# A change to a kernel

A Trainium2 kernel in Tile. Each change is traced through the code before it is run; then its result is given, and at the end why.

## The inputs

From the reference program:

~~~python
D_MODEL = 2048
BATCH = 1
SEQ = 256
DEPTH = 2
N_A_LAYERS = DEPTH // 2
N_B_LAYERS = DEPTH - N_A_LAYERS
SSM_EXPAND = 2
D_INNER = SSM_EXPAND * D_MODEL
SSM_HEAD_DIM = 64
SSM_HEADS = D_INNER // SSM_HEAD_DIM
SSM_GROUPS = 8
SSM_HEADS_PER_GROUP = SSM_HEADS // SSM_GROUPS
SSM_STATE = 128
CONV_K = 4
SSD_CHUNK = 256
CONV_DIM = D_INNER + 2 * SSM_GROUPS * SSM_STATE
A_IN_DIM = D_INNER + CONV_DIM + SSM_HEADS
GNORM_GROUPS = SSM_GROUPS
ATT_HEADS = 16
ATT_HEAD_DIM = D_MODEL // ATT_HEADS
ATT_WIDTH = ATT_HEADS * ATT_HEAD_DIM
B_IN_DIM = 2 * ATT_WIDTH
KV_DIM = 2 * ATT_WIDTH
MOBA_BLOCK = 256
MOBA_TOPK = 3
Q_CHUNK = 32
ROPE_THETA = 10000.0
EPS = 1e-5
kernel_name = "yoco_mamba2_moba_hybrid"
_drawn_inputs = setup_inputs
def setup_inputs(seed: int = 0) -> dict:
    key = jax.random.key(seed)
    ks = jax.random.split(key, 20)
    f32 = jnp.float32
    def nrm(k, shape, scale):
        return jax.random.normal(k, shape, f32) * scale
    def gain(k, shape):
        return 1.0 + 0.01 * jax.random.normal(k, shape, f32)
    dt = jnp.exp(jax.random.uniform(ks[5], (N_A_LAYERS, SSM_HEADS), f32)
                 * (math.log(0.1) - math.log(0.001)) + math.log(0.001))
    dt_bias = dt + jnp.log(-jnp.expm1(-dt))
    return {
        "x": jax.random.normal(ks[0], (BATCH, SEQ, D_MODEL), f32),
        "a_norm_g": gain(ks[1], (N_A_LAYERS, D_MODEL)),
        "a_w_in": nrm(ks[2], (N_A_LAYERS, D_MODEL, A_IN_DIM), D_MODEL ** -0.5),
        "a_conv_w": nrm(ks[3], (N_A_LAYERS, CONV_K, CONV_DIM), CONV_K ** -0.5),
        "a_conv_b": nrm(ks[4], (N_A_LAYERS, CONV_DIM), 0.01),
        "a_dt_bias": dt_bias,
        "a_A_log": jnp.log(jax.random.uniform(ks[6], (N_A_LAYERS, SSM_HEADS), f32, 1.0, 16.0)),
        "a_D": 1.0 + 0.1 * jax.random.normal(ks[7], (N_A_LAYERS, SSM_HEADS), f32),
        "a_gnorm_g": gain(ks[8], (N_A_LAYERS, D_INNER)),
        "a_w_out": nrm(ks[9], (N_A_LAYERS, D_INNER, D_MODEL), D_INNER ** -0.5),
        "kv_norm_g": gain(ks[10], (D_MODEL,)),
        "w_kv": nrm(ks[11], (D_MODEL, KV_DIM), D_MODEL ** -0.5),
        "b_norm_g": gain(ks[12], (N_B_LAYERS, D_MODEL)),
        "b_w_in": nrm(ks[13], (N_B_LAYERS, D_MODEL, B_IN_DIM), D_MODEL ** -0.5),
        "b_w_out": nrm(ks[14], (N_B_LAYERS, ATT_WIDTH, D_MODEL), ATT_WIDTH ** -0.5),
        "final_norm_g": gain(ks[15], (D_MODEL,)),
    }
def setup_inputs(seed=0):
    import zlib
    import numpy as np
    out = dict(_drawn_inputs(seed))
    spreads = {}
    factors = {'a_norm_g': 5.022,
     'a_conv_b': 5.757,
     'a_gnorm_g': 7.993,
     'kv_norm_g': 8.0,
     'b_norm_g': 8.0,
     'final_norm_g': 166.176,
     'a_D': 12.813}
    for name, (base, spread) in spreads.items():
        noise = np.random.default_rng([zlib.crc32(name.encode()), seed]).standard_normal(out[name].shape)
        drawn = base * np.exp(spread * noise) if base else spread * noise
        out[name] = __import__('jax').numpy.asarray(drawn.astype(out[name].dtype))
    for name, factor in factors.items():
        out[name] = (out[name] * factor).astype(out[name].dtype)
    return out
~~~

## The kernel

This version passes the check below. Parts that the changes do not touch are left out, as marked.

~~~python
import math
from contextlib import ExitStack
import concourse.bass as bass
import concourse.tile as tile
from concourse import mybir
from concourse._compat import with_exitstack
from concourse.masks import make_identity
F32 = mybir.dt.float32
F32R = mybir.dt.float32r
I32 = mybir.dt.int32
AF = mybir.ActivationFunctionType
OP = mybir.AluOpType
P = 128
L = 256
D = 2048
DI = 4096
CONV = 6144
NIN = 10304
G = 8
NH = 16
NEG = -1.0e30
EPS = 1e-5
RAW_BUFS = 4
HI_BUFS = 5
LOOK = 3
MAIN_BANKS = 4
LAG = 1500.0
MARGIN = 750.0
MARGIN_PE = 3000.0
ORDER = "B0 d0 C0 x0 z0 x1 z1 z3 x2 B1 z2 x3 o0 o1 C1 x4 o2 z4 x5 z5 o3 x6 z6 o10 x7 o11 o12 o21 z7 o23 o13 o22 o20 p0 p1 p2 p3".split()
LOAD = 4700.0
WRITE = 5000.0
READ = 7000.0
CALM = 7000.0
STREAM = "z7"
LULL = 1500.0
CROSS = 180.0
class Slots:
    def __init__(self, pool, sizes, banks=None):
        self.pool, self.banks, self.held = pool, banks, {}
        self.shape = {t: shape for t, (shape, _) in sizes.items()}
        self.idle = {t: list(range(n)) for t, (_, n) in sizes.items()}
    def free(self, tag):
        return len(self.idle[tag])
    def make(self, tag, i):
        return self.pool.tile(self.shape[tag], F32, name=tag, tag=f"{tag}{i}", bufs=1)
    def take(self, tag):
        assert self.idle[tag], tag
        i = self.idle[tag].pop(0)
        t = self.make(tag, i)
        self.held[t.tensor.name, t.offset] = tag, i
        if self.banks is not None:
            self.banks.add(t.tensor.name)
        return t
    def give(self, key):
        tag, i = self.held.pop(key)
        self.idle[tag].append(i)
class Parts(Slots):
    def __init__(self, pool, tag, place, shape, n):
        super().__init__(pool, {tag: (shape, n)})
        self.place, self.n, self.tile = place, n, None
    def make(self, tag, i):
        if self.tile is None:
            rows, *cols = self.shape[tag]
            self.tile = self.pool.tile([rows, self.n, *cols], F32, name=tag, tag=self.place)
        return self.tile[:, i]
class Clock:
    def __init__(self):
        self.writes, self.reads, self.last, self.banks = {}, {}, 0.0, set()
    def part(self, a):
        if a.tensor.name in self.banks:
            return a.tensor.name, 0, 0
        row = a.ap[0][0]
        first = a.offset % row if row else a.offset
        return a.tensor.name, first, first + sum(step * (n - 1) for step, n in a.ap[1:])
    def after(self, log, part, engine):
        name, lo, hi = part
        return max([end + (engine.latency if by is engine else CROSS) for x, y, end, by in log.get(name, ())
                    if x <= hi and y >= lo], default=0.0)
    def put(self, log, part, end, engine):
        name, lo, hi = part
        log[name] = [e for e in log.get(name, ()) if e[0] < lo or e[1] > hi][-7:] + [(lo, hi, end, engine)]
class Paced:
    def __init__(self, clock, engine, cost, latency):
        self.clock, self.engine, self.cost, self.latency, self.ns = clock, engine, cost, latency, 0.0
    def __getattr__(self, name):
        call = getattr(self.engine, name)
        def run(out, *args, **kw):
            c = self.clock
            ins = [c.part(a) for a in (*args, *kw.values()) if isinstance(a, bass.AP)]
            to = c.part(out)
            start = max([self.ns, c.after(c.writes, to, self), c.after(c.reads, to, self)]
                        + [c.after(c.writes, i, self) for i in ins])
            self.ns = c.last = start + self.cost(name, out, args, kw)
            c.put(c.writes, to, self.ns, self)
            for i in ins:
                c.put(c.reads, i, self.ns, self)
            return call(out, *args, **kw)
        return run
class Side:
    def __init__(self, clock, engines):
        self.gens, self.clock, self.engines = [], clock, engines
    def add(self, gen, ready=None):
        self.gens.append([gen, ready, self.clock.last])
    def advance(self, entry):
        gen, ready, _ = entry
        if ready is not None and not ready():
            return 0
        before = [e.ns for e in self.engines]
        at = 0.0
        try:
# ... lines 112 to 114 left out
        except StopIteration:
            self.gens.remove(entry)
        entry[2] = max([entry[2], at] + [e.ns for e, b in zip(self.engines, before) if e.ns > b])
        return 1
    def some(self, most):
        PE = self.engines[0]
        for entry in list(self.gens):
            if most <= 0 or any(e.ns > PE.ns + LAG for e in self.engines):
                return
            if entry[2] <= PE.ns - (MARGIN_PE if getattr(entry[1], "pe", False) else MARGIN):
                most -= self.advance(entry)
    def step(self):
        return sum([self.advance(entry) for entry in list(self.gens)])
@with_exitstack
def trunk_kernel(ctx: ExitStack, tc: tile.TileContext, x, xT, params, heads, a_w_in, a_w_dt, a_w_out, w_kv, b_w_in,
# ... lines 130 to 132 left out
    def is_ap(v):
        return isinstance(v, bass.AP)
    def pe_cost(name, out, args, kw):
        n = math.prod(out.shape[1:])
        if name == "transpose":
            return n / 1.2
        if kw["rhs"].dtype == F32R:
            return n / 2.4 + 13.5
        return 4 * n / 2.4 * (0.56 if out.shape[0] == 64 else 1.02)
    def act_cost(name, out, args, kw):
        fixed = 50.0 if args[0].tensor.name in clock.banks else 93.0
        return math.prod(out.shape[1:]) / 1.2 + fixed + 94.0 * sum(
            is_ap(kw.get(k)) for k in ("scale", "bias", "accum_out"))
    def dve_cost(name, out, args, kw):
        n = max(math.prod(a.shape[1:]) for a in (out, *filter(is_ap, args)))
        scalars = {"tensor_scalar": args[1:3], "scalar_tensor_tensor": args[1:2]}.get(name, ())
        return n / 0.96 + 69.0 + 60.0 * sum(map(is_ap, scalars))
    PE = Paced(clock, nc.tensor, pe_cost, 0.0)
    ACT = Paced(clock, nc.scalar, act_cost, 143.0)
    DVE = Paced(clock, nc.vector, dve_cost, 127.0)
    POOL, SP = nc.gpsimd, nc.sync
    def dram(t, offset, ap):
        return bass.AP(tensor=t.tensor, offset=t.offset + offset, ap=ap)
    const = ctx.enter_context(tc.tile_pool(name="const", bufs=1))
    big = ctx.enter_context(tc.tile_pool(name="big", bufs=1))
    wts = ctx.enter_context(tc.tile_pool(name="wts", bufs=RAW_BUFS))
    hbm = ctx.enter_context(tc.tile_pool(name="hbm", bufs=1, space=bass.MemoryType.DRAM))
    psum = ctx.enter_context(tc.tile_pool(name="psum", bufs=1, space=bass.MemoryType.PSUM))
    scratch = ExitStack()
    work = scratch.enter_context(tc.tile_pool(name="ssd", bufs=2, reuse_waits="tile"))
    S = [Slots(work, {"T": ([P, 512], 2), "u": ([P, 4, L], 1), "xs": ([P, 4, L], 4), "xd": ([P, 2, 512], 1),
# ... lines 164 to 166 left out
    B = {}
    ctx.enter_context(tc.manual_schedule())
    side = Side(clock, [PE, ACT, DVE])
    def of(tag):
        return next(s for s in (banks, S[0], spare) if tag in s.shape)
    def can(*tags):
        def ready():
            return all(of(t).free(t) >= tags.count(t) for t in tags)
        ready.pe = "s" in tags
        return ready
    def take(tag):
        return of(tag).take(tag)
    freed = []
    def give(*tiles):
        for t in tiles:
            key = t.tensor.name, t.offset
            freed.append((next(s for s in (banks, S[0], spare) if key in s.held), key, clock.last))
    def settle(until):
        for f in [f for f in freed if f[2] <= until]:
            f[0].give(f[1])
            freed.remove(f)
    def force(until):
        settle(math.inf)
        hurry[0] = True
        while not until():
            assert side.step(), "side work waits for itself"
            settle(math.inf)
        hurry[0] = False
    def some(most):
        settle(PE.ns - MARGIN)
        side.some(most)
    def copied(t, begin=0.0, issue=700.0):
        copies[0] = max(PE.ns, copies[0], begin) + issue
        clock.put(clock.writes, clock.part(t), copies[0] + READ, POOL)
        return copies[0] + READ
    hurry = [False]
    quiet = [0.0]
    def lull(more=0.0):
        return hurry[0] or PE.ns >= quiet[0] + more
    def begun_now(begin=0.0):
        quiet[0] = max(PE.ns, quiet[0], begin) + LULL
    def make_room(tag):
        force(can(tag))
    blocks = []
    def block(w, n, ks, operand, form, evac, key):
        blocks.append(dict(w=w, n=n, ks=ks, operand=operand, form=form, evac=evac, key=key))
    units = []
    def lay_out():
        for b in blocks:
            ks = b["ks"][::16 if b["form"] == "dt" else 2]
            if b["form"] == "rows":
                units.extend([(b, k, None) for k in ks[:3]] + [(b, k, j) for j in (0, 1) for k in ks[3:]])
            else:
                units.extend((b, k, None) for k in ks)
        def late(first, n, m):
            i = next(i for i, u in enumerate(units) if u[0] is first)
            p, q = units[i:i + n], units[i + n:i + 2 * n]
            units[i:i + 2 * n] = p[:n - m] + q[:n - m] + p[n - m:] + q[n - m:]
        units[:17] = [units[i] for i in (0, 9, 1, 10, *range(2, 8), 11, 12, 13, 8, *range(14, 17))]
        late(blocks[n_out], 4, 2)
        late(blocks[n_fin], 8, 2)
    RAW, HI, LO = {}, {}, {}
    loads, copies, ended = [0.0], [0.0], {}
    def load(u):
        if u >= len(units) or units[u][2] == 1:
            return
        b, k, _ = units[u]
        if b["form"] == "dt":
            t = wts.tile([P, 16, 64], F32, name="raw_dt", tag="raw")
            SP.dma_start(t.rearrange("p k c -> p (k c)"), b["w"])
        else:
            t = RAW.get(u)
            if t is None:
                t = wts.tile([P, 2, 512], F32, name="raw", tag="raw")
                SP.dma_start(t.rearrange("p i c -> p (i c)"), b["w"][b["n"], k // 2])
        RAW[u] = t
        loads[0] = max(loads[0] + 1200.0, DVE.ns)
        clock.put(clock.writes, clock.part(t), loads[0] + LOAD, SP)
    def split(u):
        b, k, j = units[u]
        if j == 1:
            HI[u], LO[u] = HI.pop(("kept", k)), LO.pop(("kept", k))
            return lambda: None
        t = RAW.pop(u)
        if b["form"] == "dt":
            HI[u] = big.tile([P, 16, P], F32R, name="dtp", tag="y6")
            hi, lo = HI[u][:, :, :64], HI[u][:, :, 64:]
        else:
            hi = wts.tile([P, 2, 512], F32R, name="hi", tag="hi", bufs=HI_BUFS)
            lo = wts.tile([P, 2, 512], F32R, name="lo", tag="lo", bufs=HI_BUFS)
            HI[u], LO[u] = hi, lo
        if j == 0:
            HI["kept", k], LO["kept", k] = hi, lo
        ACT.ns = max(ACT.ns, ended.get(u - HI_BUFS, 0.0))
        if not u:
            def part(i):
                if i == 0:
                    DVE.tensor_copy(hi[:, i, :], t[:, i, :])
                else:
                    ACT.activation(hi[:, i, :], t[:, i, :], AF.Copy)
                yield
                DVE.tensor_sub(lo[:, i, :], t[:, i, :], hi[:, i, :].bitcast(F32))
            return part
        ACT.activation(hi, t, AF.Copy)
        return lambda: DVE.tensor_sub(lo, t, hi.bitcast(F32))
    accs, held = {}, []
    def bank(name):
        t = psum.tile([P, 512], F32, name=name, tag="mm", bufs=MAIN_BANKS)
        clock.banks.add(t.tensor.name)
        return t
    def products(u):
        b, k, row = units[u]
        acc = accs.setdefault(id(b), {})
        if b["form"] == "dt":
            ps, w = bank("ps_dt"), HI.pop(u)
            for i in range(16):
                PE.matmul(ps, lhsT=w[:, i, :], rhs=b["operand"](i), start=i == 0, stop=i == 15)
            b["evac"](ps)
            some(4)
            return
        hi, lo, k0, k1 = HI.pop(u), LO.pop(u), b["ks"][0], b["ks"][-1]
        last = k + 1 == k1
        rows = (0, 1) if row is None else (row,)
        if u < 8:
            x = [b["operand"](k + i) for i in range(2)]
            order = (0, 2, 1, 4, 3, 5) if u == 0 else range(6)
            for j in rows:
                if k == k0:
                    acc[j] = bank("ps")
            for n, (low, w, i) in enumerate([(0, hi, 0), (0, hi, 1), (L, hi, 0), (L, hi, 1), (0, lo, 0), (0, lo, 1)][o]
                                            for o in order):
                for j in rows:
                    PE.matmul(acc[j], lhsT=x[i][:, low + j * P:low + (j + 1) * P], rhs=w[:, i, :],
                              start=k == k0 and n == 0, stop=False)
            for _ in range(1 if u < 4 else 2):
                next(prep)
            return
        for j in rows:
            if k == k0:
                acc[j] = bank("ps")
            for i in range(2):
                xo = b["operand"](k + i)
                first, end = k + i == k0, k + i == k1
                xh, xl = xo[:, j * P:(j + 1) * P], xo[:, L + j * P:L + (j + 1) * P]
                PE.matmul(acc[j], lhsT=xh, rhs=hi[:, i, :], start=first, stop=False)
                PE.matmul(acc[j], lhsT=xl, rhs=hi[:, i, :], start=False, stop=False)
                PE.matmul(acc[j], lhsT=xh, rhs=lo[:, i, :], start=False, stop=end)
                if not end:
                    some(2)
            if last and u == 9:
                held.append((acc[j], j))
            elif last:
                b["evac"](acc[j], j)
            if u == 8:
                next(prep)
            some(2)
    turned = [0]
    def turn(ps, t, rows=None):
        if rows is not None:
            ACT.activation(ps, ps, AF.Copy, scale=rows[:, t:t + 1])
        if t == 0:
            make_room("U")
            st["U"] = take("U")
            turned[0] += 1
            st["D"] = hbm.tile([L, 512], F32, name="turned", tag=f"D{turned[0] % 2}")
        make_room("T")
        T, U, D = take("T"), st["U"], st["D"]
        DVE.transpose(T.rearrange("p (q j l) -> p q j l", q=4, j=4), ps.rearrange("p (j q l) -> p q j l", q=4, j=4))
        SP.dma_start(D[t * P:(t + 1) * P, :], T)
        written = DVE.ns + WRITE
        freed.append((S[0], (T.tensor.name, T.offset), written))
        if t:
            for q in range(4):
                src = bass.AP(tensor=D.tensor, offset=D.offset + q * P, ap=[[512, 32], [32 * 512, 8], [1, P]])
                POOL.dma_start(U[32 * q:32 * q + 32].rearrange("p (b c) -> p b c", b=8), src)
            begun_now(written)
            return U, copied(U, written, 4 * 600.0)
        return U, None
    def by_channel(U):
        return U.rearrange("p (b j l) -> p j b l", b=8, j=4)
    def in_32s(a):
        return a.rearrange("p j (b l) -> p j b l", l=32)
    xt = [big.tile([P, 8, L], F32, name=f"xt{t}", tag=f"y{4 + t}") for t in range(2)]
    xv = x[0].rearrange("(t p) d -> p t d", p=P)
    x01 = big.tile([P, 528], F32, name="x01", tag="y1")
    g_a = x01[:, 0:16]
    def load_x(k, n):
        c = 16 + L * k
        to = x01[:, c if k else 0:c + L] if k < 2 else xt[k // 8][:, k % 8:k % 8 + n, :].rearrange("p k l -> p (k l)")
        SP.dma_start(to, xT[:, c if k else 0:c + n * L])
    def x_pair(k):
        return x01[:, 16:] if k == 0 else xt[k // 8][:, k % 8:k % 8 + 2, :].rearrange("p k l -> p (k l)")
    RAW[0] = wts.tile([P, 2, 512], F32, name="raw", tag="raw")
    for i in range(2):
        load_x(i, 1)
        nc.scalar.dma_start(RAW[0][:, i, :], a_w_in[16, 0][:, i * 512:(i + 1) * 512])
    ident = const.tile([P, P], F32, name="ident")
    make_identity(nc, ident)
    par = const.tile([P, 336], F32, name="par")
    dta = const.tile([64, 2], F32, name="dta")
    tri = const.tile([P, 384], F32, name="tri", tag="c0")
    POOL.memset(tri, 1.0)
    for c in (0, 256):
        POOL.affine_select(out=tri[:, c:c + P], in_=tri[:, c:c + P], compare_op=OP.is_ge, fill=0.0, base=0,
                           pattern=[[1, P]], channel_multiplier=-1)
    def rsqrt(t, count, whole=False):
        v, h, y, a = (t[:, i, :] for i in range(4))
        DVE.tensor_scalar(v, v, 1.0 / count, EPS, op0=OP.mult, op1=OP.add)
        if DVE.ns > PE.ns and not whole:
            yield
        DVE.tensor_scalar(y.bitcast(I32), v.bitcast(I32), 1, None, op0=OP.logical_shift_right)
        DVE.tensor_scalar(h, v, -0.5, None, op0=OP.mult)
        if DVE.ns > PE.ns and not whole:
            yield
        DVE.tensor_scalar(y.bitcast(I32), y.bitcast(I32), -1, 0x5F3759DF, op0=OP.mult, op1=OP.add)
        if DVE.ns > PE.ns and not whole:
            yield
        for _ in range(3):
            DVE.tensor_mul(a, y, y)
            if DVE.ns > PE.ns and not whole:
                yield
            DVE.tensor_mul(a, a, h)
            if DVE.ns > PE.ns and not whole:
                yield
            DVE.scalar_tensor_tensor(y, a, 1.5, y, op0=OP.add, op1=OP.mult)
            if DVE.ns > PE.ns and not whole:
                yield
    def root(t, count):
        v, h, y, a = (t[:, i, :] for i in range(4))
        DVE.tensor_scalar(v, v, 1.0 / count, EPS, op0=OP.mult, op1=OP.add)
        ACT.activation(h, v, AF.Sqrt)
        DVE.reciprocal(y, h)
        DVE.tensor_mul(a, y, y)
        DVE.tensor_mul(a, a, v)
        DVE.tensor_scalar(a, a, -0.5, 1.5, op0=OP.mult, op1=OP.add)
        DVE.tensor_mul(y, y, a)
    ones = const.tile([P, 2], F32, name="ones")
    DVE.memset(ones[:, 0:1], 1.0)
    ACT.activation(ones[:, 1:2], ones[:, 0:1], AF.Sqrt)
    ss = const.tile([P, 2, 4], F32, name="ss")
    early = big.tile([P, 2, 1024], F32, name="early", tag="y0")
    DVE.memset(early[:, 0, 512:512 + P], 1.0)
    warm = take("s")
    def warm_up():
        w = early[:, 0, 512:512 + P]
        PE.matmul(warm.rearrange("p (a c) -> p a c", a=4), lhsT=w, rhs=w[:, None, :].to_broadcast([P, 4, P]),
                  start=True, stop=True)
    warm_up()
    warm_up()
    nt = const.tile([P, 4, 2], F32, name="r0")
    r0 = nt[:, 2, :]
    r0h = const.tile([P, 2], F32, name="r0h")
    def squares(h):
        total, s = early[:, 0, :512], early[:, 1, h % 2 * 512:(h % 2 + 1) * 512]
        v = x_pair(2 * h)
        ACT.activation(s if h else total, v, AF.Square)
        if h:
            DVE.tensor_add(total, total, s)
    def first_norm():
        p = take("s")
        for t in range(2):
            for i in range(2):
                PE.matmul(p[:, t:t + 1], lhsT=early[:, 0, i * L + t * P:i * L + (t + 1) * P], rhs=ones[:, 0:1],
                          start=i == 0, stop=i == 1)
        DVE.tensor_copy(nt[:, 0, :], p[:, 0:2])
        give(p)
        root(nt, D)
        DVE.tensor_scalar(r0h, r0, 0.5, None, op0=OP.mult)
    cbias, cw = par[:, 0:48], par[:, 112:304]
    g_gn, g_kv, g_b, Dv = par[:, 48:80], par[:, 80:96], par[:, 96:112], par[:, 304:336]
    negA = const.tile([64, 1], F32, name="negA")
    def parameters():
        ACT.activation(negA, dta[:, 1:2], AF.Exp)
        DVE.tensor_scalar(negA, negA, -1.0, None, op0=OP.mult)
    def operand(dst, v, gain):
        ACT.activation(dst[:, :L], v, AF.Copy, scale=gain)
        DVE.scalar_tensor_tensor(dst[:, L:], v, gain, dst[:, :L].bitcast(F32), op0=OP.mult, op1=OP.subtract)
    def operands(dst, v, n=L):
        ACT.activation(dst[:, :, :n], v, AF.Copy)
        DVE.tensor_sub(dst[:, :, n:], v, dst[:, :, :n].bitcast(F32))
    hT = big.tile([P, 16, 2 * L], F32R, name="hT", tag="op")
# ... lines 448 to 450 left out
    def h_gen():
        for k in range(16):
            operand(hT[:, k, :], x_pair(k // 2 * 2)[:, k % 2 * L:(k % 2 + 1) * L], g_a[:, k:k + 1])
            st["h", k] = True
            yield
    def dt_evac(ps):
        w = big.tile([P, 5, L], F32, name="dtw", tag="y7")
# ... lines 458 to 467 left out
        give(p)
        DVE.tensor_scalar(v, v, dta[:, 0:1], None, op0=OP.add)
        side.add(dt_gen(w))
    def dt_gen(w):
# ... lines 472 to 476 left out
        DVE.tensor_scalar(m, e, 2.0, None, op0=OP.add)
# ... lines 478 to 486 left out
        DVE.scalar_tensor_tensor(m, m, 1.0, s, op0=OP.add, op1=OP.mult)
        DVE.tensor_scalar(e, u, 0.0, None, op0=OP.max)
        dt = s2
        DVE.scalar_tensor_tensor(dt, m, 2.0, e, op0=OP.mult, op1=OP.add)
        yield
        a, b = m, e
        DVE.tensor_scalar(b, dt, negA, None, op0=OP.mult)
# ... lines 494 to 496 left out
        AC = hbm.tile([64, L], F32, name="AC")
# ... lines 498 to 501 left out
        DVE.tensor_copy(b[0:64, :], dt)
        yield DVE.ns + 3000.0
        yield can("s")
        p = take("s")[:, :L].rearrange("p (t c) -> p t c", t=2)
# ... lines 506 to 508 left out
        dal = const.tile([P, 2, P], F32, name="dal", tag="c1")
# ... lines 510 to 512 left out
    def conv_gen(U, there, c, key, group=None):
# ... lines 514 to 531 left out
        DVE.scalar_tensor_tensor(v, u, 1.0, v, op0=OP.add, op1=OP.mult)
# ... lines 533 to 537 left out
        U = u.rearrange("p j l -> p (j l)")
# ... lines 539 to 541 left out
        X = hbm.tile([P, 1024], F32, name="turned_x", tag=f"X{group % 2}")
        SP.dma_start(X, U)
        written = DVE.ns + WRITE
        for b in range(4):
            src = bass.AP(tensor=X.tensor, offset=X.offset + b * L, ap=[[1024, 32], [32 * 1024, 4], [1, L]])
            POOL.dma_start(U[32 * b:32 * b + 32].rearrange("p (a c) -> p a c", a=4), src)
        yield copied(U, written, 4 * 600.0)
        yield lambda: "dal" in st and can("xd")()
        xd = take("xd")
        for t in range(2):
# ... lines 552 to 557 left out
    def conv_evac(c, key, group=None):
        def evac(ps, t):
            U, there = turn(ps, t, r0)
            if t:
                side.add(conv_gen(U, there, c, key, group))
        return evac
    def cb_gen(q):
        B, C = st.pop(("B", q)), st.pop(("C", q))
        yield max(when["B", q], when["C", q])
        for j in range(4):
            yield can("s", "cb")
# ... lines 569 to 576 left out
    def c_evac(q):
        base = conv_evac(40 + 4 * q, ("C", q))
        def evac(ps, t):
            base(ps, t)
            if t:
                side.add(cb_gen(q), lambda: ("B", q) in st and ("C", q) in st)
        return evac
    def em_gen(g, j):
        c = 4 * g + j
        E = take("em")
        AC = st["AC"]
        R = bass.AP(tensor=AC.tensor, offset=AC.offset + 2 * c * L, ap=[[0, P], [L, 2], [1, L]])
# ... lines 589 to 600 left out
        st["em", g, j], when["em", g, j] = E, clock.last
        st["ems", g] = st.get(("ems", g), 0) + 1
        if st["ems", g] == 4:
            give(st["cb", g])
    def y_gen(g):
        yield lambda: ("xd", g) in st and st.get(("ems", g)) == 4
        yield max(when["xd", g], *(when["em", g, j] for j in range(4)))
        yield can("s", "s")
        xd, y = st["xd", g], st["xs", g]
        Q = []
        for i in (0, 2):
            q = take("s").rearrange("p (j l) -> p j l", j=2)
            Q.append(q)
            for j in (i, i + 1):
                E = st.pop(("em", g, j))
# ... lines 616 to 640 left out
    def norm_gen(g):
        y = st.pop(("y", g))
        if g == 4:
            yield lambda: st.get(("n", 3)) == 4
        if g > 4:
            yield lambda: ("done", "o13" if g == 7 else "o3") in st
        s = big.tile([P, 4, L], F32, name="squares", tag=f"y{g % 5}")
        ACT.activation(s, y, AF.Square)
# ... lines 649 to 661 left out
        R = s[:, 0, :]
# ... lines 663 to 670 left out
        yn[g] = big.tile([P, 4, 2 * L], F32R, name=f"yn{g}", tag=f"y{g % 5}")
# ... lines 672 to 676 left out
    def z_gen(U, there, g):
        yield there
        if g in (1, 3):
            yield lambda: g == 1 or st.get(("n", 1)) == 4
            z = big.tile([P, 1024], F32, name=f"z{g}", tag="y4")
        else:
            yield can("z")
            z = take("z")
        ACT.activation(z, U, AF.Tanh)
        yield
        DVE.scalar_tensor_tensor(z, z, 1.0, U, op0=OP.add, op1=OP.mult)
        give(U)
        st["z", g] = z
    def z_evac(g):
        def evac(ps, t):
            U, there = turn(ps, t, r0h)
            if t:
                side.add(z_gen(U, there, g))
        return evac
    def x_evac(g):
        base = conv_evac(4 * g, ("xs", g), g)
        def evac(ps, t):
            base(ps, t)
            if not t:
                return
            for j in range(4):
                side.add(em_gen(g, j), lambda: "AC" in st and can("em")() and lull())
            side.add(y_gen(g))
            side.add(norm_gen(g), lambda: st.get(("n", g)) == 4)
        return evac
    def h_op(k):
        return hT[:, k, :]
    def open_b():
        force(lambda: not side.gens)
        scratch.close()
        p = scratch.enter_context(tc.tile_pool(name="att", bufs=2, reuse_waits="tile"))
        B["p"] = p
        S[0] = Slots(p, {"T": ([P, 512], 2), "U": ([P, 1024], 3), "q": ([P, 2, L], 2),
                         "Es": ([P, 2, 384], 2), "m": ([P, 16], 2), "PT": ([P, 2, 384], 1)})
        B["x1T"] = [p.tile([P, 8, L], F32, name=f"x1T{i}", tag=f"V{i}", bufs=1) for i in range(2)]
        cs = p.tile([P, 2, L], F32, name="cs", bufs=1)
        POOL.dma_start(cs, rope_cs)
        B["cs"] = cs
        negm = const.tile([P, L], F32, name="negm", tag="c1")
        POOL.memset(negm, 0.0)
        POOL.affine_select(out=negm[:, P:], in_=negm[:, P:], compare_op=OP.is_ge, fill=NEG, base=0,
                           pattern=[[-1, P]], channel_multiplier=1)
        B["negm"] = negm
    def x1_load(t):
        for n in range(4):
            yield lambda: lull(LULL) and ("o", n) in st and can("T")()
            x1, w, c = B["x1"][t], take("T"), slice(n * 512, (n + 1) * 512)
            POOL.dma_start(w, xv[:, t, c])
            begun_now()
            yield copied(w)
            DVE.tensor_add(x1[:, c], x1[:, c], w)
            give(w)
            st["x1", t] = n
# ... lines 735 to 754 left out
    def x1_turned(n):
        x1, c = B["x1"], slice(n * 512, (n + 1) * 512)
        yield can("U")
        W = take("U")
        X = hbm.tile([L, 512], F32, name="turned_x1", tag=f"X1{n % 2}")
        for t in range(2):
            T = W[:, t * 512:(t + 1) * 512]
            DVE.transpose(T.rearrange("p (q j l) -> p q j l", q=4, j=4),
                          x1[t][:, c].rearrange("p (j q l) -> p q j l", q=4, j=4))
            SP.dma_start(X[t * P:(t + 1) * P, :], T)
        written = DVE.ns + WRITE
        freed.append((S[0], (W.tensor.name, W.offset), written))
        U = B["x1T"][0][:, n * 4:n * 4 + 4, :].rearrange("p k l -> p (k l)")
# ... lines 768 to 787 left out
    def out_evac(n, first, last):
        def evac(ps, t):
            if "x1" not in B:
                B["x1"] = [big.tile([P, D], F32, name=f"x1{i}", tag=f"y{7 - i}") for i in range(2)]
            v = B["x1"][t][:, n * 512:(n + 1) * 512]
            if first:
# ... lines 794 to 796 left out
                return
            if last and st.get(("x1", t), -1) < n:
                force(lambda: st.get(("x1", t), -1) >= n)
            DVE.tensor_add(v, ps, v)
            if t == 0 or not last:
                return
            if n == 0:
                B["kvop"] = big.tile([P, 16, 2 * L], F32R, name="kvop", tag="op")
            side.add(x1_gen(n) if n > 1 else x1_turned(n))
            if n == 3:
                side.add(r1_gen())
                B["K"] = [big.tile([P, 8, L], F32, name=f"K{i}", tag=f"y{4 + i}") for i in range(2)]
        return evac
    def r1_gen():
        yield lambda: all(("squares", n, t) in st for n in range(4) for t in range(2))
        p = B["p"]
        r1 = p.tile([P, 4, 2], F32, name="r1", bufs=1)
# ... lines 814 to 817 left out
        r1h = p.tile([P, 2], F32, name="r1h", bufs=1)
        DVE.tensor_scalar(r1h, r1, 0.5, None, op0=OP.mult)
        B["r1h"] = r1h
        yield can("s")
        R = take("s")[:, :L]
# ... lines 823 to 825 left out
        rB = const.tile([P, L], F32, name="rB", tag="c0")
# ... lines 827 to 829 left out
        csr = p.tile([P, 2, L], F32, name="csr", bufs=1)
        DVE.tensor_mul(csr, B["cs"], rB[:, None, :].to_broadcast([P, 2, L]))
        B["csr"] = csr
        bop = [big.tile([P, 4, 2 * L], F32R, name=f"bop{i}", tag=f"y{i}") for i in range(4)]
        B["bop"] = bop
        for k in range(0, 16, 2):
            yield PE.ns + CALM
            i = k % 8 // 4 * 4
            w = by_channel(B["x1T"][0][:, i:i + 4, :].rearrange("p k l -> p (k l)")) if k < 8 else in_32s(B["x1T"][1][:, i:i + 4, :])
            w = w[:, k % 4:k % 4 + 2]
            for e in range(2):
# ... lines 841 to 845 left out
        B["V"] = [p.tile([P, 2, 1024], F32, name=f"V{i}", tag=f"V{i}", bufs=1) for i in range(2)]
# ... lines 847 to 849 left out
    for name in ORDER:
# ... lines 851 to 854 left out
        elif kind in "BCxz":
            col = {"B": 16, "C": 18, "x": 8, "z": 0}[kind] + i
            evac = {"B": lambda q: conv_evac(32 + 4 * q, ("B", q)), "C": c_evac, "x": x_evac, "z": z_evac}[kind](i)
            block(a_w_in, col, range(16), h_op, "x", evac, "h")
        else:
            n = i % 10
            ks = range(8 * (i // 10), 8 * (i // 10) + 8) if kind == "o" else range(24, 32)
            if name == "p0":
                n_out = len(blocks)
            block(a_w_out, n, ks, lambda k: yn[k // 4][:, k % 4, :], "x", out_evac(n, i < 10 and kind == "o", kind == "p"), "yn")
    def rope(dst, u, cs):
        tmp = take("T")
        t, dst = in_32s(tmp.rearrange("p (h l) -> p h l", h=2)), in_32s(dst)
        cos, sin = (in_32s(cs[:, i:i + 1, :]).to_broadcast([P, 2, 8, 32]) for i in range(2))
        DVE.tensor_mul(t[0:64], u[64:128], sin[64:128])
        DVE.tensor_mul(t[64:128], u[0:64], sin[0:64])
        DVE.tensor_mul(dst, u, cos)
        DVE.tensor_add(dst, dst, t)
        give(tmp)
    class Half:
        def __init__(self, U, i, left):
            self.U, self.heads, self.left = U, by_channel(U)[:, 2 * i:2 * i + 2], left
        def read(self):
            self.left[0] -= 1
            if not self.left[0]:
                give(self.U)
    def two(U):
        left = [2]
        return [Half(U, i, left) for i in range(2)]
    def k_evac(n):
        def gen(half, there, h):
            yield there
            yield can("T")
            rope(B["K"][h // 8][:, h % 8:h % 8 + 2, :], half.heads, B["csr"])
            half.read()
            st["k", h] = True
        def evac(ps, t):
            U, there = turn(ps, t)
            if t:
                for i, half in enumerate(two(U)):
                    side.add(gen(half, there, 4 * n + 2 * i), lambda: "csr" in B)
        return evac
    def v_evac(n):
        def evac(ps, t):
            if "V" not in B:
                force(lambda: "V" in B)
            ACT.activation(B["V"][n // 2][:, t, n % 2 * 512:(n % 2 + 1) * 512], ps, AF.Copy,
                           scale=B["r1h"][:, t:t + 1])
            if n == 3 and t:
                B["oop"] = big.tile([P, 16, 2 * L], F32R, name="oop", tag="op")
        return evac
    scale = float(P) ** -0.5
    def att_gen(half, there, h0):
# ... lines 908 to 910 left out
        q = take("q")
        rope(q, half.heads, B["cs"])
        half.read()
        yield lambda: ("k", h0) in st and can("Es", "m")()
        E, m = take("Es"), take("m")
        Kh = [B["K"][h0 // 8][:, h0 % 8 + e, :] for e in range(2)]
        Vh = [B["V"][h0 // 8][:, :, (h0 % 8 + e) * P:(h0 % 8 + e + 1) * P] for e in range(2)]
        for e in range(2):
# ... lines 919 to 924 left out
            yield
            DVE.tensor_tensor_reduce(E[:, e, 0:128], Sc[:, 0:128], negm[:, P:], 1.0, NEG, OP.add, OP.max,
                                     m[:, 2 * e:2 * e + 1])
            DVE.tensor_tensor_reduce(E[:, e, 128:384], Sc[:, 128:384], negm, 1.0, NEG, OP.add, OP.max,
                                     m[:, 2 * e + 1:2 * e + 2])
            give(Sc)
# ... lines 931 to 944 left out
        W = take("PT")
        DVE.transpose(W.rearrange("p e l -> p (e l)").rearrange("p (b k l) -> p k b l", b=4, k=6),
                      E.rearrange("p e (k b l) -> p (e k) b l", k=3, b=4))
        X = hbm.tile([P, 768], F32, name="turned_E", tag=f"E{h0 // 2 % 2}")
        SP.dma_start(X, W.rearrange("p e l -> p (e l)"))
        written = DVE.ns + WRITE
        freed.append((S[0], (W.tensor.name, W.offset), written))
        for b in range(4):
# ... lines 953 to 973 left out
        gate = st.pop(("gate", h0))
        DVE.tensor_mul(gate.heads, in_32s(o), gate.heads)
        give(o)
        yield
        operands(in_32s(B["oop"][:, h0:h0 + 2, :]), gate.heads, 8)
        gate.read()
        st["op", h0] = st["op", h0 + 1] = True
    def q_evac(n):
        def evac(ps, t):
            U, there = turn(ps, t)
            if t:
                for i, half in enumerate(two(U)):
                    side.add(att_gen(half, there, 4 * n + 2 * i))
        return evac
    def gate_gen(U, there, n):
        yield there
        for c in (slice(0, 512), slice(512, 1024)):
            yield can("T")
            th = take("T")
            ACT.activation(th, U[:, c], AF.Tanh, scale=0.5)
            yield
            DVE.scalar_tensor_tensor(U[:, c], th, 1.0, U[:, c], op0=OP.add, op1=OP.mult)
            give(th)
        for i, half in enumerate(two(U)):
            st["gate", 4 * n + 2 * i] = half
    def zb_evac(n):
        def evac(ps, t):
            U, there = turn(ps, t)
            if t:
                side.add(gate_gen(U, there, n))
        return evac
    def b_op(k):
        return B["bop"][k // 4][:, k % 4, :]
# ... lines 1007 to 1010 left out
    for kind, n in ("z0", "q0", "q1", "q2", "z1", "q3", "z2", "z3"):
        n = int(n)
        if kind == "q":
            block(b_w_in, n, range(16), b_op, "x", q_evac(n), "b")
        else:
            block(b_w_in, 4 + n, range(16), b_op, "x", zb_evac(n), "b")
    def fin_add(n, t, ps):
        v = B["x1"][t][:, n * 512:(n + 1) * 512]
        DVE.tensor_add(v, ps, v)
        make_room("T")
        s = take("T")
        ACT.activation(s, v, AF.Square, accum_out=ss[:, t, n:n + 1])
        give(s)
        return v
    def fin_evac(n):
        def evac(ps, t):
            if n == 1 and t == 0:
                ACT.activation(ones[:, 1:2], ones[:, 0:1], AF.Sqrt)
            if n == 0 and t == 0:
                B["gf"] = big.tile([P, D], F32, name="gf", tag="y0")
                POOL.dma_start(B["gf"], dram(final_norm_g, 0, [[0, P], [1, D]]))
            v = fin_add(n, t, ps)
            DVE.tensor_mul(v, v, B["gf"][:, n * 512:(n + 1) * 512])
        return evac
    def fin_part():
        p = B["p"].tile([P, 2], F32, name="part", bufs=1)
        DVE.tensor_reduce(p, ss[:, :, 0:3], axis=mybir.AxisListType.X, op=OP.add)
        DVE.tensor_scalar(p, p, 1.0 / D, EPS, op0=OP.mult, op1=OP.add)
        B["part"] = p
    def last_evac(ps, t):
        if t == 0:
            fin_part()
        o, gf = B["x1"][t], B["gf"]
        v, v2 = o[:, 1536:1792], o[:, 1792:]
        DVE.tensor_add(v, ps[:, :256], v)
        DVE.tensor_add(v2, ps[:, 256:], v2)
        make_room("T")
        sq, w = take("T"), B["p"].tile([P, 7], F32, name="sfin", bufs=2)
        s, s2, b, m, h, y, a = (w[:, i:i + 1] for i in range(7))
        ACT.activation(sq[:, :256], v, AF.Square, accum_out=s)
        DVE.scalar_tensor_tensor(sq[:, 256:], v2, 1.0, v2, op0=OP.mult, op1=OP.mult, accum_out=s2)
        give(sq)
        DVE.scalar_tensor_tensor(b, s2, 1.0 / D, B["part"][:, t:t + 1], op0=OP.mult, op1=OP.add)
        ACT.activation(y, s, AF.Sqrt, bias=b, scale=1.0 / D)
        DVE.scalar_tensor_tensor(m, s, 1.0 / D, b, op0=OP.mult, op1=OP.add)
        DVE.tensor_scalar(h, m, -0.5, None, op0=OP.mult)
        DVE.reciprocal(y, y)
        DVE.scalar_tensor_tensor(a, y, h, y, op0=OP.mult, op1=OP.mult)
        DVE.scalar_tensor_tensor(y, a, 1.5, y, op0=OP.add, op1=OP.mult)
        for engine, c, e in ((DVE, 0, 256), (ACT, 256, 1024), (DVE, 1024, 1536), (None, 1536, 2048)):
            if engine is ACT:
                ACT.activation(o[:, c:e], o[:, c:e], AF.Copy, scale=y)
            elif engine is DVE:
                DVE.tensor_scalar(o[:, c:e], o[:, c:e], y, None, op0=OP.mult)
            else:
                DVE.scalar_tensor_tensor(o[:, c:e], o[:, c:e], y, gf[:, c:e], op0=OP.mult, op1=OP.mult)
            SP.dma_start(dram(out, t * P * D + c, [[D, P], [1, e - c]]), o[:, c:e])
    n_fin = len(blocks)
    for n in range(4):
        block(b_w_out, n, range(16), lambda k: B["oop"][:, k, :], "rows" if n == 3 else "x",
              last_evac if n == 3 else fin_evac(n), "op")
    names = {id(blocks[i]): name for i, name in names.items()}
    lay_out()
    first_p = next(i for i, u in enumerate(units) if u[0] is blocks[n_out])
    prep = h_gen()
    load(0)
    load(1)
    load_x(2, 2)
    load(2)
    load_x(4, 2)
    load(3)
    part = split(0)
    for i in range(2):
        half = part(i)
        for step in (half, prep) if i == 0 else (prep, half):
            next(step)
        next(half, None)
    banks.give((warm.tensor.name, warm.offset))
    load(4)
    load_x(6, 2)
    begun = 1
    for u in range(len(units)):
        while begun <= min(u + (1 if u < 4 else 2 if u < 8 else LOOK), len(units) - 1):
            split(begun)()
            load(begun + RAW_BUFS)
            if begun < 5:
                load_x(6 + 2 * begun, 2)
            if begun == 5:
                SP.dma_start(par, params)
                SP.dma_start(dta, heads)
            begun += 1
        for h in {3: (0,), 4: (1,), 5: (2,), 6: (3,), 7: (4,), 9: (5,), 10: (6, 7)}.get(u, ()):
            squares(h)
        if u == 11:
            first_norm()
            for ps, j in held:
                blocks[0]["evac"](ps, j)
            parameters()
        if u == 12:
            DVE.tensor_scalar(par[:, 0:48], par[:, 0:48], 0.5, None, op0=OP.mult)
            DVE.tensor_scalar(cw, cw, 0.5, None, op0=OP.mult)
        b, k, _ = units[u]
        need = b["key"], k + (15 if b["form"] == "dt" else 1)
        if need not in st:
            force(lambda: need in st)
        if u == first_p + 4:
            open_b()
        products(u)
        ended[u] = PE.ns
        if k + 2 > b["ks"][-1]:
            st["done", names.get(id(b))] = True
    scratch.close()
_OUTS = [((1, 256, 2048), 'float32')]
def _rope_table():
    import numpy as _np
    f = _np.float32
    inv = f(10000.0) ** (-_np.arange(0, 128, 2, dtype=f) / f(128))
    ang = _np.arange(256, dtype=f)[:, None] * inv[None, :]
    cos, sin = _np.cos(ang).T, _np.sin(ang).T
    return _np.ascontiguousarray(_np.stack([_np.concatenate([cos, cos]), _np.concatenate([sin, -sin])], axis=1),
                                 dtype=f)
def _laid_out(inputs):
    import numpy as _np
    def tiles(w):
        k, n = w.shape
        return w.reshape(k // 256, 2, 128, n // 512, 512).transpose(3, 0, 2, 1, 4).reshape(n // 512, k // 256, 128, 1024)
    def channels(v):
        return v.reshape(-1, 128).T
    i = {n: _np.asarray(a) for n, a in inputs.items()}
    w = i["a_w_in"][0]
    first = w.shape[1] - 64
    dt = w[:, first:].reshape(16, 128, 64).transpose(1, 0, 2).reshape(128, 1024)
    conv = _np.concatenate([channels(i["a_conv_w"][0][t]) for t in range(4)], axis=1)
    d = _np.repeat(i["a_D"][0].reshape(32, 2), 64, axis=1).T
    params = _np.concatenate([channels(i["a_conv_b"]), channels(i["a_gnorm_g"]),
                              channels(i["kv_norm_g"]), channels(i["b_norm_g"]), conv, d], axis=1)
    heads = _np.stack([i["a_dt_bias"][0], i["a_A_log"][0]], axis=1)
    xt = _np.concatenate([channels(i["a_norm_g"]), i["x"][0].T.reshape(16, 128, 256).transpose(1, 0, 2).reshape(128, 4096)], axis=1)
    return [("x", i["x"]), ("xT", xt), ("params", params), ("heads", heads), ("a_w_in", tiles(w[:, :first])), ("a_w_dt", dt),
            ("a_w_out", tiles(i["a_w_out"][0])), ("w_kv", tiles(i["w_kv"])), ("b_w_in", tiles(i["b_w_in"][0])),
            ("b_w_out", tiles(i["b_w_out"][0])), ("final_norm_g", i["final_norm_g"]), ("rope_cs", _rope_table())]
def kernel(**inputs):
    import numpy as _np
    import concourse.bacc as _bacc
    import concourse.tile as _tile
    from concourse import mybir as _mybir
    from concourse.bass_utils import run_bass_kernel_spmd as _run
    nc = _bacc.Bacc("TRN2", target_bir_lowering=False, num_devices=1)
    arrays, args = {}, []
    named = [(n, _np.ascontiguousarray(a)) for n, a in _laid_out(inputs)]
    for name, a in named:
        arrays[f"in_{name}_dram"] = a
        args.append(nc.dram_tensor(f"in_{name}_dram", a.shape, _mybir.dt.from_np(a.dtype), kind="ExternalInput").ap())
    for i, (shape, dtype) in enumerate(_OUTS):
        dt = _mybir.dt.from_np(_np.dtype(dtype))
        args.append(nc.dram_tensor(f"out_{i}_dram", shape, dt, kind="ExternalOutput").ap())
    with _tile.TileContext(nc) as tc:
        trunk_kernel(tc, *args)
    r = _run(nc, [arrays], core_ids=[0])
    got = tuple(r.results[0][f"out_{i}_dram"] for i in range(len(_OUTS)))
    return got[0]
~~~

## The check

Each version is built for the chip and then run in the instruction-level simulator with its race detector on. The run must end, and the outputs must be finite and agree with the reference within bounds. A version can fail by a data race, a semaphore race, a deadlock, NaN or inf, wrong values, a read of memory that it has not written, or a refusal by the build. The simulator fills memory that was never written with NaN and refuses most reads of bytes that still belong to an earlier tile. Tile gives a tile its slot at its first write; tiles of one tag take their slots in the order in which the code first writes them, while other ready work may be reordered; a deadlock over slots is found when the kernel is built.

## Change 1, to the kernel above

~~~diff
--- before.py
+++ after.py
@@ -20,7 +20,7 @@
 NH = 16
 NEG = -1.0e30
 EPS = 1e-5
-RAW_BUFS = 4
+RAW_BUFS = 9
 HI_BUFS = 5
 LOOK = 3
 MAIN_BANKS = 4
@@ -227,20 +227,22 @@
         late(blocks[n_fin], 8, 2)
     RAW, HI, LO = {}, {}, {}
     loads, copies, ended = [0.0], [0.0], {}
+    def slot(u):
+        return u % RAW_BUFS
     def load(u):
         if u >= len(units) or units[u][2] == 1:
             return
         b, k, _ = units[u]
         if b["form"] == "dt":
-            t = wts.tile([P, 16, 64], F32, name="raw_dt", tag="raw")
+            t = wts.tile([P, 16, 64], F32, name="raw_dt", tag=f"raw{slot(u)}", bufs=1)
             SP.dma_start(t.rearrange("p k c -> p (k c)"), b["w"])
         else:
             t = RAW.get(u)
             if t is None:
-                t = wts.tile([P, 2, 512], F32, name="raw", tag="raw")
+                t = wts.tile([P, 2, 512], F32, name="raw", tag=f"raw{slot(u)}", bufs=1)
                 SP.dma_start(t.rearrange("p i c -> p (i c)"), b["w"][b["n"], k // 2])
         RAW[u] = t
-        loads[0] = max(loads[0] + 1200.0, DVE.ns)
+        loads[0] = max(loads[0] + 1200.0, ended.get(u - RAW_BUFS, 0.0))
         clock.put(clock.writes, clock.part(t), loads[0] + LOAD, SP)
     def split(u):
         b, k, j = units[u]
@@ -253,7 +255,7 @@
             hi, lo = HI[u][:, :, :64], HI[u][:, :, 64:]
         else:
             hi = wts.tile([P, 2, 512], F32R, name="hi", tag="hi", bufs=HI_BUFS)
-            lo = wts.tile([P, 2, 512], F32R, name="lo", tag="lo", bufs=HI_BUFS)
+            lo = wts.tile([P, 2, 512], F32R, name="lo", tag=f"raw{slot(u)}", bufs=1)
             HI[u], LO[u] = hi, lo
         if j == 0:
             HI["kept", k], LO["kept", k] = hi, lo
@@ -356,7 +358,7 @@
         SP.dma_start(to, xT[:, c if k else 0:c + n * L])
     def x_pair(k):
         return x01[:, 16:] if k == 0 else xt[k // 8][:, k % 8:k % 8 + 2, :].rearrange("p k l -> p (k l)")
-    RAW[0] = wts.tile([P, 2, 512], F32, name="raw", tag="raw")
+    RAW[0] = wts.tile([P, 2, 512], F32, name="raw", tag="raw0", bufs=1)
     for i in range(2):
         load_x(i, 1)
         nc.scalar.dma_start(RAW[0][:, i, :], a_w_in[16, 0][:, i * 512:(i + 1) * 512])
@@ -1077,8 +1079,14 @@
     load(1)
     load_x(2, 2)
     load(2)
+    load(3)
     load_x(4, 2)
-    load(3)
+    for u in range(4, RAW_BUFS):
+        load(u)
+        if u < 9:
+            load_x(2 * u - 2, 2)
+    SP.dma_start(par, params)
+    SP.dma_start(dta, heads)
     part = split(0)
     for i in range(2):
         half = part(i)
@@ -1086,18 +1094,10 @@
             next(step)
         next(half, None)
     banks.give((warm.tensor.name, warm.offset))
-    load(4)
-    load_x(6, 2)
     begun = 1
     for u in range(len(units)):
         while begun <= min(u + (1 if u < 4 else 2 if u < 8 else LOOK), len(units) - 1):
             split(begun)()
-            load(begun + RAW_BUFS)
-            if begun < 5:
-                load_x(6 + 2 * begun, 2)
-            if begun == 5:
-                SP.dma_start(par, params)
-                SP.dma_start(dta, heads)
             begun += 1
         for h in {3: (0,), 4: (1,), 5: (2,), 6: (3,), 7: (4,), 9: (5,), 10: (6, 7)}.get(u, ()):
             squares(h)
@@ -1117,6 +1117,7 @@
             open_b()
         products(u)
         ended[u] = PE.ns
+        load(u + RAW_BUFS)
         if k + 2 > b["ks"][-1]:
             st["done", names.get(id(b))] = True
     scratch.close()
~~~

### Trace

1. Hunks in order.
 - `RAW_BUFS` goes from 4 to 9.
 - `slot(u)` is new and returns `u % RAW_BUFS`. In `load`, both raw tiles change from the shared tag `"raw"` to `f"raw{slot(u)}"` with `bufs=1`. The pacing estimate now uses `ended.get(u - RAW_BUFS, 0.0)`.
 - In `split`, `lo` moves from tag `"lo"` with five slots to `f"raw{slot(u)}"` with `bufs=1`. `hi` keeps tag `"hi"` with five slots.
 - `RAW[0]` gets tag `"raw0"`.
 - Nine raw loads, the `load_x` calls and the `par`/`dta` loads are all issued before the first split.
 - The loads inside the `begun` loop are removed, and `load(u + RAW_BUFS)` is added after `products(u)`.
 PSUM tags and explicit semaphores are untouched.

2. Space. One tile `[P, 2, 512]` of four-byte elements takes 4096 bytes per partition. Before: 4 raw + 5 hi + 5 lo = 14 tiles, 56 KiB. After: 9 `raw0`..`raw8` + 5 hi = 14 tiles, 56 KiB. `raw_dt` `[P, 16, 64]` is also 4096 bytes, so the tag sizes do not grow. The sum is unchanged.

3. Coverage of loads. Before the loop: `load(0)`, `load(1)`, `load(2)`, `load(3)`, then `range(4, 9)`, so units 0 to 8. After `products(0)` comes `load(9)`, after `products(1)` comes `load(10)`. At trip `u` the splits reach at most `u + 3`, while loads have reached `u + 8`. At the tail, `load` returns for `u >= len(units)`. No split finds a missing `RAW` entry.

4. Coverage of x. The old order loaded x pairs 2, 4, 6, then `6 + 2 * begun` for `begun` 1 to 4, giving 8, 10, 12, 14. The new loop gives `2 * u - 2` for u = 4 to 8: 6, 8, 10, 12, 14. The set is the same, and `u < 9` is always true for `range(4, 9)`.

5. `par` and `dta` are loaded earlier. Both are `const` tiles with tags of their own, and their first printed reads (`dta` in `parameters`, `par` at `u == 12`) come later in the code. The move only advances a write.

6. Does the shared tag let `lo` take its slot? Take unit 0, where `slot(0)` is 0. `RAW[0]` has tag `"raw0"`, `bufs=1`, and its first write is the `nc.scalar.dma_start(RAW[0][:, i, :], ...)` pair. That tile owns the only slot of `raw0`.

7. `split(0)` does `t = RAW.pop(u)`, which is that tile, then creates `lo` with `tag=f"raw{slot(u)}", bufs=1`, again `raw0`. The `lo` handle is a new tile, not a view of `t`. It gets its slot at its first write, which must come after `t` is released, and that release depends on every accessor of `t`.

8. Unit 0 by hand. `part(0)`: `DVE.tensor_copy(hi[:, 0, :], t[:, 0, :])`, then `DVE.tensor_sub(lo[:, 0, :], t[:, 0, :], ...)`. The second instruction is the first write of `lo`. `part(1)` then runs `ACT.activation(hi[:, 1, :], t[:, 1, :], AF.Copy)` and `DVE.tensor_sub(lo[:, 1, :], t[:, 1, :], ...)`.
 So the first sub needs `raw0` free. `raw0` is free only after the last read of `t`, which is the second sub. The second sub writes the same tile `lo`, which has no slot until the first sub gets one, and it stands behind the first on the DVE queue, which the Trainium skill's PSUM page describes as strict FIFO. The cycle is closed.

9. Could a builder that ignores an instruction's wait on itself escape? For a middle unit, say 20 (slot 2), the lambda holds one `DVE.tensor_sub(lo, t, hi.bitcast(F32))`. It is the last reader of `t` and the first writer of `lo`, so the only blocker besides the ACT copy is the instruction itself. Such leniency might cover that unit, but not unit 0: its two subs both read `t` and both write `lo`, and they are distinct instructions. The cycle in step 8 stands either way.

10. Could the handover be reordered so all reads of `t` come first? The ACT copy of `t[:, 1, :]` could move ahead, but both subs read `t` and write `lo`. Any first write of `lo` leaves the other sub's read of `t` pending. No order of the two works.

11. Is there a line that frees `t` early? `split` pops the Python entry from `RAW`, which touches no slot. `banks.give((warm.tensor.name, warm.offset))` concerns PSUM `warm` only. Nothing printed releases `t` by hand, and `Slots` reuse does not apply, since `wts` tiles are made directly. The `manual_schedule` context has no printed text; the verdict needs only that a tile's slot is held until its accessors are done.

12. Other new handovers. `load(u + 9)` after `products(u)` takes the slot of `lo` for `u`, whose last readers are the `rhs=lo[:, i, :]` matmuls already traced: a normal forward wait. In the "rows" block, `lo` is kept for the `j == 1` visit five units later. From a `j == 0` unit the target `u + 9` is either the final `j == 1` unit, where `units[u][2] == 1` returns, or beyond the end. That place is harmless. The dt unit makes no `lo`, so its slot passes from `raw_dt` to the next raw tile.

13. Left-out parts (`advance`, the middle of several generators, the tail of `r1_gen`) do not touch tags `raw*` in any printed line, and the cycle lies wholly in printed code.

14. Weighing. Space, load coverage and the moved x and parameter loads all hold. The one fault is certain on every schedule and met at the first weight split: `lo` of unit 0 waits for the slot of the raw tile that it is computed from, and that tile cannot be released until `lo` is written. The forecast is a slot deadlock, expected while the kernel is built.

Verdict before the run: it deadlocks (chance of passing: 4 in 100).

### Result

The version deadlocked.

~~~text
DeadlockException: Deadlock detected!
Tile lo_132 (needed by I-136, InstTensorTensor from kernel.py::98) is waiting for a slot of tag 'raw0' of pool 'wts' (bufs=1); all of that tag's slots are held by raw_77.
Tile hi_226 (needed by I-228, InstActivation from kernel.py::98) is waiting for a slot of tag 'hi' (without tag= or offset=, a tile's tag is its name) of pool 'wts' (bufs=5); all of that tag's slots are held by hi_131, hi_141, hi_163, hi_185, hi_205.
If the tiles on a line above must be live at the same time, raise bufs= for their tag or give some of them another tag.
  line 1168, in kernel: with _tile.TileContext(nc) as tc:
~~~

## Trying a fix

Step 8 found this: lo_132 is unit 0's `lo`, I-136 its first `DVE.tensor_sub`, and raw_77 is `RAW[0]` in the single slot of `raw0`. hi_226 follows: the matmuls that would free the five `hi` slots are blocked. `lo` needs another slot than its source.

~~~diff
--- before.py
+++ after.py
@@ -243,5 +243,5 @@
                 SP.dma_start(t.rearrange("p i c -> p (i c)"), b["w"][b["n"], k // 2])
         RAW[u] = t
-        loads[0] = max(loads[0] + 1200.0, ended.get(u - RAW_BUFS, 0.0))
+        loads[0] = max(loads[0] + 1200.0, ended.get(u - RAW_BUFS + 1, 0.0))
         clock.put(clock.writes, clock.part(t), loads[0] + LOAD, SP)
     def split(u):
@@ -256,5 +256,5 @@
         else:
             hi = wts.tile([P, 2, 512], F32R, name="hi", tag="hi", bufs=HI_BUFS)
-            lo = wts.tile([P, 2, 512], F32R, name="lo", tag=f"raw{slot(u)}", bufs=1)
+            lo = wts.tile([P, 2, 512], F32R, name="lo", tag=f"raw{slot(u - 1)}", bufs=1)
             HI[u], LO[u] = hi, lo
         if j == 0:
@@ -1083,7 +1083,7 @@
     load_x(4, 2)
     for u in range(4, RAW_BUFS):
-        load(u)
-        if u < 9:
-            load_x(2 * u - 2, 2)
+        if u < RAW_BUFS - 1:
+            load(u)
+        load_x(2 * u - 2, 2)
     SP.dma_start(par, params)
     SP.dma_start(dta, heads)
@@ -1118,5 +1118,5 @@
         products(u)
         ended[u] = PE.ns
-        load(u + RAW_BUFS)
+        load(u + RAW_BUFS - 1)
         if k + 2 > b["ks"][-1]:
             st["done", names.get(id(b))] = True
~~~

`lo` of unit `u` takes the slot that raw unit `u - 1` left at its split; unit 0 takes the empty `raw8`. `load(u + 8)` reuses that slot after `products(u)`. Every wait then points backwards in the code. Eight units are loaded ahead in the same 14 tiles. The kept `lo` tiles of the last block stay safe, since their loads return at `j == 1`. The earlier burst of loads remains untested; a pass is likely. Chance of passing: 85 in 100.

The patched version passed the check.

The pass bears out giving `lo` the slot of the previous unit's raw tile; the patch cures the fault. It keeps the shared slots and the 14 tiles, and gives up one unit of lookahead: units 0 to 7 instead of 0 to 8 are loaded before the first split. Of the five kept `lo` tiles of the last block, only the first two have a `load(u + 8)` that returns at `j == 1`; for the other three `load` returns because `u + 8` lies past the last unit. The four hunks were tested only together, and the patched version was not run on a chip.

## Why change 1 failed

By Tile's rule, a tile gets its slot at its first write, and a tag with one slot hands it over only when the earlier tile's accessors are done. An output that takes over its own input's slot therefore cannot begin while another instruction that needs that output still has to read the input. Before the change, the separate `"lo"` tag with five slots protected these lines.

On a chip. The build stops while the instructions are being ordered, so no program exists and nothing reaches a chip.

The trace in hindsight. The forecast of a deadlock was right. Step 8 decided it, with the two subs of unit 0 run by hand; step 10 showed that reordering gives no escape. The result bears out steps 7 and 11: `t` still held its slot when `lo` needed one, and the stop came in the build. It does not settle step 9's question about a single sub that is both last reader of `t` and first writer of `lo`: the message lists no `lo` of a later unit, likely because those subs stand behind unit 0's. The patched version avoids that case, since `lo` no longer shares a slot with its own source. Step 13 rightly set the left-out lines aside.

To carry over. When a change puts an instruction's output tile under the same single-slot tag as its input, list every reader of the input. If one of them can run only after the output's first write, the slot can never be handed over. By the rule as stated, a first write that itself reads the input already blocks the handover, so do not count on an instruction's wait on itself being let off.
